# A change to a kernel

A Trainium2 kernel in raw Bass. Each change is traced through the code before it is run; then its result is given, and at the end why.

## The inputs

From the reference program:

~~~python
D_MODEL = 1024
BATCH = 1
SEQ = 256
DEPTH = 2
CTX_LEN = 256
GRID_W = 64
MLA_HEADS = 8
QK_NOPE_DIM = 64
QK_ROPE_DIM = 32
QK_HEAD_DIM = QK_NOPE_DIM + QK_ROPE_DIM
V_HEAD_DIM = 64
Q_LORA_RANK = 256
KV_LORA_RANK = 128
MLA_OUT = MLA_HEADS * V_HEAD_DIM
CONV_DIM = 512
CONV_K = 3
IN_SPLITS = [Q_LORA_RANK,
             Q_LORA_RANK + KV_LORA_RANK,
             Q_LORA_RANK + KV_LORA_RANK + QK_ROPE_DIM,
             Q_LORA_RANK + KV_LORA_RANK + QK_ROPE_DIM + CONV_DIM,
             Q_LORA_RANK + KV_LORA_RANK + QK_ROPE_DIM + 2 * CONV_DIM]
D_IN = Q_LORA_RANK + KV_LORA_RANK + QK_ROPE_DIM + 3 * CONV_DIM
KV_COL_START = Q_LORA_RANK
KV_COL_END = Q_LORA_RANK + KV_LORA_RANK + QK_ROPE_DIM
MIX_WIDTH = MLA_OUT + CONV_DIM
D_FF = 2816
N_MOD = 9
ROPE_BASE = 10000.0
EPS = 1e-6
Q_BLOCK = 128
ATTN_SCALE = 1.0 / math.sqrt(QK_HEAD_DIM)
DEPTH_2 = 1
D_MIX = D_MODEL
ML_HEADS = 4
ML_HEAD_DIM = 128
ML_WIDTH = ML_HEADS * ML_HEAD_DIM
HG_HEADS = 4
CONV_W = 3
def setup_inputs(seed=0):
    out = dict(first_inputs(seed))
    for name, value in second_inputs(seed + 1).items():
        if name != "x":
            out[name + "_2"] = value
    return out
def setup_inputs(seed=0):
    import zlib
    import numpy as np
    out = dict(_drawn_inputs(seed))
    spreads = {}
    factors = {'ctx': 3.245,
     'b_ada': 3.037,
     'q_norm_w': 8.0,
     'kv_norm_w': 8.0,
     'norm1_w_2': 2.976,
     'mlstm_norm_w_2': 14.704,
     'hgrn_lb_logits_2': 8.0,
     'hgrn_norm_w_2': 3.113,
     'norm2_w_2': 6.541}
    for name, (base, spread) in spreads.items():
        noise = np.random.default_rng([zlib.crc32(name.encode()), seed]).standard_normal(out[name].shape)
        drawn = base * np.exp(spread * noise) if base else spread * noise
        out[name] = __import__('jax').numpy.asarray(drawn.astype(out[name].dtype))
    for name, factor in factors.items():
        out[name] = (out[name] * factor).astype(out[name].dtype)
    return out
~~~

## The kernel

This version passes the check below. Parts that the changes do not touch are left out, as marked.

~~~python
from contextlib import ExitStack
import numpy as np
import concourse.bass as bass
from concourse import mybir
F32 = mybir.dt.float32
F32R = mybir.dt.float32r
U32 = mybir.dt.uint32
ACT = mybir.ActivationFunctionType
ALU = mybir.AluOpType
AX_X = mybir.AxisListType.X
P = 128
D = 1024
KC = D // P
CTX, LAT = 256, 256
# ... lines 15 to 19 left out
HEADS, NOPE, ROPE, VD = 8, 64, 32, 64
# ... lines 21 to 33 left out
MSCALE = P ** -0.5
# ... lines 35 to 53 left out
UP = FC
# ... lines 55 to 70 left out
COND_STEP = 9
def _column_steps():
    steps = {}
    for name, first in (("10", 3), ("20", 2), ("11", 2)):
# ... lines 75 to 85 left out
def _order():
    order = []
    for i in range(DEPTH):
        for n in (1, 2):
            name = f"{n}{i}"
            order += [(f"up{name}", p) for p in range(UP)]
# ... lines 92 to 95 left out
    order += [("up", j) for j in range(UP)] + [("down", j) for j in range(4 * len(GROUPS))]
    return order
ORDER = _order()
AT = {unit: at for at, unit in enumerate(ORDER)}
N_UNITS = len(ORDER)
def _columns_behind():
    behind, n = {}, 0
    for unit in ORDER:
        of, j = unit
        counts = [COLUMN_STEPS.get((of, j), 0)] if of.startswith("up") else \
            [COLUMN_STEPS.get((of, 2 * j + sub), 0) for sub in range(2)]
        behind[AT[unit]] = list(range(n, n + sum(counts)))
        n += sum(counts)
    assert n == len(COLUMNS) and COLUMNS[sum(len(behind[at]) for at in range(AT["up11", COND_STEP]))] == ("mod", 0)
    return behind
COLUMNS_BEHIND = _columns_behind()
# ... lines 112 to 117 stand in the diff
    "ml_q": lambda w, hg: 0, "ml_k": lambda w, hg: w, "hg_zf": lambda w, hg: hg + w, "hg_zb": lambda w, hg: hg + 2 * w,
    "hg_q": lambda w, hg: hg, "ml_v": lambda w, hg: 2 * w, "hg_v": lambda w, hg: hg + 3 * w,
    "ml_o": lambda w, hg: 3 * w, "hg_g": lambda w, hg: hg + 4 * w}
def build_program(nc, stream, sides_in, columns_in, cond_in, x_in, ctx2_in, params_in, consts_in, out, until=None):
    with ExitStack() as stack:
        def sb(name, shape):
# ... lines 124 to 139 left out
        small = sb("small", [P, 116])
# ... lines 141 to 146 left out
        with ExitStack() as shared:
            h_hi = shared.enter_context(nc.sbuf_tensor("h_hi", [P, KC, T], F32R))
# ... lines 149 to 155 left out
        def sem(name):
            if name not in sems:
                sems[name] = stack.enter_context(nc.semaphore(name))
            return sems[name]
# ... lines 160 to 162 left out
        def const(name, a=0, n=None, rows=P):
            first, width = CONSTS[name]
            held, first = (consts, first) if first < EARLY_CONSTS else (late, first - EARLY_CONSTS)
            return held[0:rows, first + a:first + a + (width - a if n is None else n)]
# ... lines 167 to 181 left out
        x_updated = sem("x_updated")
        UPDATES = [f"{s}{i}" for i in range(DEPTH) for s in ("ffn1", "mix", "ffn2")]
        BANKED = UPDATES + ["mix_b", "ffn_b"]
        NORMS = [(f"norm{n + 1}{i}", 3 * i + n, CTX if i == DEPTH - 1 and n == 2 else 0)
# ... lines 186 to 189 left out
        UPDATED = {name: updates for name, updates, _ in NORMS}
        START = {name: t0 for name, _, t0 in NORMS}
        OUT_BANK = (2, 3, 6, 7, 0, 1, 2, 3)
        PAIR_BANKS = ((0, 1), (2, 3), (6, 7))
# ... lines 194 to 204 left out
        DELAYED = ["norm10", "norm20", "norm30", "norm11", "norm21", "norm31"]
# ... lines 206 to 213 left out
        def raw_parts(name, kc=KC):
            return (1 if START[name] else 2) * kc + sum((1 if START[other] else 2) * KC for other in DELAYED[:DELAYED.index(name)])
        def halves(name):
            return ((1, 0, CTX), (0, CTX, T)) if START[name] == 0 else ((0, CTX, T),)
        THEN = {"norm20": ("in0", 0), "norm30": ("up20", 0), "norm11": ("up11", 0), "norm21": ("in1", 0), "norm31": ("up21", 0)}
# ... lines 219 to 221 left out
        OPERAND_AREA = {"norm10": 1, "norm20": 0, "norm30": 0, "norm11": 1, "norm21": 0, "norm31": 0, "norm_a": 0, "norm_b": 0}
        RAW_AREA = {"norm10": 0, "norm20": 1, "norm30": 1, "norm11": 0, "norm21": 1, "norm31": 1}
# ... lines 224 to 243 left out
        def raw_units(name):
            return 0 if name not in DELAYED else FIRST_RAW if name == "norm10" else RAW_UNITS
# ... lines 246 to 337 left out
        gate_h = column_slots.rearrange("p s (k t) -> p (s k) t", t=LAT)
# ... lines 339 to 366 left out
        def modulation(name, kc, which):
            if name in ("norm_a", "norm_b"):
                mod, j = mods[2], ("norm_a", "norm_b").index(name)
            else:
                mod, j = mods[int(name[5])], int(name[4]) - 1
            shift = KC * 3 * j + kc
            return scales[:, kc, which:which + 1], mod[:, shift, which:which + 1]
# ... lines 374 to 376 left out
        def _(sp):
            sp.dma_start(params[:, :], params_in).then_inc(sem("params_loaded"), 16)
            for j in range(SCALE_UNITS):
                sp.dma_start(side_raw[j], sides_in[j]).then_inc(side_full[j], 16)
            sp.dma_start(consts[:, 0:EARLY_CONSTS], consts_in[:, 0:EARLY_CONSTS]).then_inc(loaded, 16)
            for n in range(n_units):
                if n >= RING:
                    sp.wait_ge(unit_begun, n + 2 - RING)
                sp.dma_start(raw[n % RING][:, :, :], stream[n]).then_inc(unit_full[n % RING], 16)
                if n == AT["up10", 0]:
                    for j in range(X_PARTS):
                        some = slice(j * KC // X_PARTS, (j + 1) * KC // X_PARTS)
                        sp.dma_start(x[:, some, :], x_in[:, some, :]).then_inc(x_full[j], 16)
                if n == AT["up10", 1]:
                    for j in range(SCALE_UNITS, len(SIDE_UNITS)):
                        sp.dma_start(side_raw[j], sides_in[j]).then_inc(sem("shift_full"), 16)
                if n == AT["up10", 2]:
                    sp.wait_ge(sem("side_sum"), len(BATCHES))
                    sp.dma_start(late[:, 0:2 * D], cond_in[0]).then_inc(loaded, 16)
                if n == AT["up11", COND_STEP]:
                    sp.wait_ge(column_done, sums_before(FIRST_MOD))
                    sp.dma_start(late[:, 0:2 * D], cond_in[1]).then_inc(loaded, 16)
                for c in COLUMNS_BEHIND[n - 1] if n else ():
                    if c >= COLUMN_RING:
                        sp.wait_ge(column_done, sums_before(c - COLUMN_RING + 1))
                    sp.dma_start(columns_raw[c % COLUMN_RING], columns_in[c]).then_inc(column_full[c % COLUMN_RING], 16)
            for s in range(COLUMN_RING):
                sp.wait_ge(column_full[s], 16 * (-(-(len(COLUMNS) - s) // COLUMN_RING)))
# ... lines 405 to 415 stand in the diff
                sp.wait_ge(sem("stored"), 16)
        @block.tensor
        def _(pe):
            class At:
                half, turned, norms, delayed, biased = 0, 0, 0, 0, 0
            def side_sum(j):
# ... lines 422 to 426 left out
                if pos == 0 and b:
                    pe.wait_ge(sem("side_row"), b)
                    if At.delayed > 1:
                        pe.wait_ge(sem("scale_moved"), At.delayed)
# ... lines 431 to 449 left out
            def split_product(acc, half, operand, chunks, first_chunk=0, begins_unit=False, start=True, stop=True):
                pe.wait_ge(half_high, half + 1)
                buffer = At.half % 2
                hi, lo = operand
# ... lines 454 to 486 left out
            def joint_product(accs, operands, await_chunk, units=1, chunks=range(KC)):
                last, ended = [None, None], False
                for sub, kc in joint_steps(chunks):
                    if kc == 0:
                        pe.wait_ge(half_ready, At.half + sub + 1)
                    if sub == 0:
                        await_chunk("h_high", kc)
                    hi, lo = operands[sub]
# ... lines 495 to 508 left out
            def normed(t0, area=0):
                hi, lo = areas[area]
# ... lines 511 to 527 left out
            def first_unit(unit, accs, at):
                hi, lo = normed(0, RAW_AREA["norm10"])
                if unit == FIRST_RAW - 1:
                    pe.wait_ge(sem("scale_moved"), 1)
                for sub in range(2):
                    pe.wait_ge(half_high, At.half + 1)
                    buffer = At.half % 2
                    for kc in range(KC):
                        if unit == sub == 0:
                            pe.wait_ge(sem("raw_ready"), raw_parts("norm10", kc + 1))
# ... lines 538 to 543 left out
                        if unit == 1 and sub == 1 and kc == 3:
                            side_turn(1)
                        if unit == 2 and sub == 0 and kc == 3:
                            bias_sums(0, at - 2)
                        if unit == 2 and sub == 1 and kc == 3:
                            bias_turn(0)
                    if unit == 1 and sub == 0:
                        sum_squares("norm10")
                    pe.wait_ge(half_ready, At.half + 1)
                    for kc in range(KC):
                        last = nc.tensor.matmul(accs[sub], w_lo[:, buffer, kc, :], hi(kc), start=False, stop=kc == KC - 1)
                    At.half += 1
                    if unit == 1 and sub == 0:
                        spread_scale("norm10")
                        for j in range(SCALE_UNITS, len(SIDE_UNITS)):
                            side_sum(j)
                last.then_inc(sem("pair_ready"), 1)
            def raw_unit(name, unit, accs, start, marks, at):
                n, t0, k = NORM_AT[name], START[name], DELAYED.index(name)
                hi, lo = normed(start, RAW_AREA[name])
                for sub in range(2):
# ... lines 565 to 572 stand in the diff
                                last.then_inc(half_begun, 1)
                            if sub == kc == 0 and m == 1:
                                last.then_inc(unit_begun, 1)
                        if unit == 0 and sub == 1 and kc == 3:
                            spread_scale(name)
                    pe.wait_ge(half_ready, At.half + 1)
                    for kc in range(KC):
                        last = nc.tensor.matmul(accs[sub], w_lo[:, buffer, kc, :], hi(kc), start=False, stop=kc == KC - 1)
# ... lines 581 to 583 left out
                    if unit == sub == 0:
                        sum_squares(name)
                    if unit == 1 and sub == 0:
                        bias_turn(k)
                if unit == 0:
# ... lines 589 to 678 left out
            def down(name, update, hidden_before, t0, norm_after):
                before = KC * BANKED.index(update)
                operand = (lambda kc: hidden_parts(name, kc)[0][:, t0:]), (lambda kc: hidden_parts(name, kc)[1][:, t0:])
                for j in range(4 * len(GROUPS)):
# ... lines 683 to 690 left out
                    if j == 3 * len(GROUPS):
                        pe.wait_ge(x_updated, before_updates(update) + 2)
# ... lines 693 to 714 left out
            def out_product(name, update, t0, norm_after, await_chunk=None):
                for j in range(4):
# ... lines 717 to 721 left out
                    if j == 3:
                        pe.wait_ge(x_updated, before_updates(update) + 2)
# ... lines 724 to 732 left out
            def mla_and_conv(i):
# ... lines 734 to 807 left out
                pe.wait_ge(sem("roped"), 11 * i + 3 + HEADS)
                pe.wait_ge(sem("key_rope"), 1 * i + 1)
                pe.wait_ge(sem("key_moved"), 8 * i + HEADS)
# ... lines 811 to 1041 left out
        def _(act):
# ... lines 1043 to 1045 left out
            def convert(at, sub, chunks=KC):
                buffer = At.half % 2
                full_wait(act, at)
                if At.half:
                    act.wait_ge(half_begun, At.half)
                nc.scalar.activation(w_hi[:, buffer, 0:chunks, :], raw[at % RING][:, 0:chunks, sub * P:(sub + 1) * P], ACT.Copy)\
                    .then_inc(half_high, 1)
                At.half += 1
            def side(b):
# ... lines 1055 to 1057 left out
                nc.scalar.activation(side_row[:, :], bank[ROW_BANK][:, 0:UNIT], ACT.Copy).then_inc(sem("side_row"), 1)
            def cond_silu(b):
                act.wait_ge(loaded, 16 + 16 * (b + 1))
                nc.scalar.activation(late[:, 0:2 * D], late[:, 0:2 * D], ACT.Silu).then_inc(sem("cond_rows"), 1)
            def square(name, kc):
                n, t0, u = NORM_AT[name], START[name], UPDATED[name]
                if u > 0:
                    act.wait_ge(x_updated, KC * (u - 1) + kc + 1)
# ... lines 1066 to 1068 left out
            def context_norm(n):
# ... lines 1070 to 1079 left out
                if 0 <= kc < KC:
# ... lines 1081 to 1083 left out
                    nc.scalar.activation(h_hi[:, kc, 0:CTX], ctx_h[kc], ACT.Copy).then_inc(sem("ctx_high"), 1)
            def raw_high(name, kc):
                if kc == 0:
                    act.wait_ge(sem("scales_ready"), DELAYED.index(name) + 1)
                if UPDATED[name]:
                    act.wait_ge(x_updated, KC * (UPDATED[name] - 1) + kc + 1)
# ... lines 1090 to 1092 left out
            def token_factor(name):
                n, t0 = NORM_AT[name], START[name]
                act.wait_ge(sem("norm_summed"), n + 1)
                nc.scalar.activation(norm_rms[:, 0:(T - t0) // P], sum_bank(name)[:, 0:(T - t0) // P], ACT.Sqrt, bias=const("eps"),
                                     scale=1.0 / D).then_inc(sem("rms_ready"), 1)
            def token_scale(name):
                n, t0 = NORM_AT[name], START[name]
                act.wait_ge(sem("rinv_spread"), n + 1)
                nc.scalar.activation(norm_scale[:, t0:], sum_bank(name)[:, 0:T - t0], ACT.Copy).then_inc(sem("scale_moved"), 1)
            def bias_row(k):
                act.wait_ge(sem("bias_sum"), k + 1)
                nc.scalar.activation(side_row[:, :], bank[BIAS_BANK][:, 0:UNIT], ACT.Copy).then_inc(sem("bias_row"), 1)
# ... lines 1105 to 1145 left out
            def modulate(name, kc):
                hi = areas[OPERAND_AREA[name]][0]
                t0 = START[name]
                if t0 == 0 and kc < KC:
                    act.wait_ge(sem("h_scaled"), h_before(name) + kc + 1)
                    s, b = modulation(name, kc, 1)
                    own.mark(nc.scalar.activation(scaled[:, kc % N_SCALED, 0:CTX], scaled[:, kc % N_SCALED, 0:CTX], ACT.Identity, bias=b, scale=s))
                if kc > 0:
                    act.wait_ge(sem("h_lat_ready"), h_before(name) + kc)
                    own.wait(own.n - (1 if kc < KC and t0 == 0 else 0))
                    nc.scalar.activation(hi(kc - 1)[:, t0:], scaled[:, (kc - 1) % N_SCALED, t0:], ACT.Copy).then_inc(sem("h_high"), 1)
            def norm(name, squared=0, then=None):
                n, t0 = NORM_AT[name], START[name]
                nc.scalar.activation(small[:, 72:73], const("eps"), ACT.Sqrt)
# ... lines 1160 to 1162 left out
                nc.scalar.activation(norm_rms[:, 0:(T - t0) // P], bank[SUM_BANK][:, 0:(T - t0) // P], ACT.Sqrt, bias=const("eps"),
                                     scale=1.0 / D).then_inc(sem("rms_ready"), 1)
                if then is not None:
                    convert(*then)
                if not modulated(name, t0):
                    return
# ... lines 1169 to 1182 stand in the diff
                convert(AT["gate", 0], 0)
                for kc in range(ADDED, KC):
                    square("final1", kc)
                nc.scalar.activation(small[:, 72:73], const("eps"), ACT.Sqrt)
                act.wait_ge(sem("square_added"), adds_before("final1") + KC)
                nc.scalar.activation(norm_rms[:, 0:chunks], sums[:, 1, :], ACT.Sqrt, bias=eps_squared, scale=1.0 / D).then_inc(sem("rms_ready"), 1)
                act.sem_inc(sem("square_ready"), KC)
                nc.scalar.activation(norm_rms[:, chunks:2 * chunks], sums[:, 0, :], ACT.Sqrt, bias=const("eps"), scale=1.0 / D)\
# ... lines 1191 to 1195 left out
            def swiglu(name, norm_name, norm_after):
                f, t0 = FFNS.index(name), START[norm_name]
                def silu(p, j):
                    act.wait_ge(sem("pair_ready"), p + (UP * f + 1))
                    if t0:
                        for part, target in enumerate((squares[:, j, 0:t0], value_parts[p % 2])):
                            nc.scalar.activation(target, bank[PAIR_BANKS[j][part]][:, 0:t0], ACT.Copy).then_inc(sem("part_copied"), 1)
# ... lines 1203 to 1206 left out
                def delayed_silu(p=0):
                    act.wait_ge(sem("gate_scaled"), sum(raw_units(other) for other in DELAYED_FFN[:DELAYED_FFN.index(norm_name)]) + p + 1)
                    act.wait_ge(sem("bias_moved"), DELAYED.index(norm_name) + 1)
                    for which, a, b in halves(norm_name):
                        last = nc.scalar.activation(squares[:, p, a:b], squares[:, p, a:b], ACT.Silu, bias=delayed_bias[p][0][which])
# ... lines 1212 to 1214 left out
                def high(p, j):
                    act.wait_ge(sem("pair_moved"), p + (UP * f + 4))
                    nc.scalar.activation(hidden_parts(name, p)[0][:, t0:], squares[:, j, t0:], ACT.Copy).then_inc(sem("hidden_high"), 1)
                if norm_name == "norm10":
                    first_norm(*(AT[f"up{name}", p] for p in range(4)), delayed_silu)
                elif norm_name in DELAYED:
                    delayed_norm(norm_name, *(AT[f"up{name}", p] for p in range(3)))
                else:
                    convert(AT[f"up{name}", 1], 0)
                for p in range(1, UP):
                    at = AT[f"up{name}", p]
                    if p == raw_units(norm_name) - 1 and norm_name in SHORT_BORDERS:
                        convert(AT[f"up{name}", p + 1], 1)
                    if p < raw_units(norm_name):
# ... lines 1229 to 1244 stand in the diff
                    high(p - 1, (p - 1) % PAIRS)
                last = (UP - 1, (UP - 1) % PAIRS)
                down(name, norm_after, lambda: silu(*last), lambda: high(*last), then=THEN.get(norm_after))
            def down(name, norm_after, *ahead, then=None):
                for n in range(2 * 4 * len(GROUPS)):
                    if n + 1 < 2 * 4 * len(GROUPS):
                        at = AT[f"down{name}", (n + 1) // 2]
                        convert(at, (n + 1) % 2, chunks=GROUPS[(n + 1) // 2 % len(GROUPS)])
                    if n < len(ahead):
# ... lines 1254 to 1256 left out
                    if n >= 7 and (n - 7) % (2 * len(GROUPS)) < 2:
                        kc = 2 * ((n - 7) // (2 * len(GROUPS))) + (n - 7) % (2 * len(GROUPS))
                        square(norm_after, kc)
                        if norm_after in DELAYED:
                            raw_high(norm_after, kc)
                if then is not None:
                    convert(AT[then], 0)
            def out_product(name, norm_after, then=None):
# ... lines 1265 to 1273 left out
            def mla_and_conv(i):
                tag, t0 = f"mix{i}", CTX if i == DEPTH - 1 else 0
                delayed_norm(f"norm2{i}", *(AT[f"in{i}", j] for j in range(3)))
                for n in range(16):
# ... lines 1278 to 1287 left out
                    if 4 <= c < 12:
                        act.wait_ge(sem("conv_sum"), 12 * i + c - 3)
                        nc.scalar.activation(conv_in[:, c - 4, t0:], bank[IN_BANK[c]][:, 0:T - t0], ACT.Copy)\
                            .then_inc(sem("conv_moved"), 1)
                    if n == 9:
                        for j, width in ((0, QR), (1, KVR)):
                            first = t0 if j == 0 else 0
                            act.wait_ge(sem("latent_norm_sum"), 2 * i + j + 1)
                            nc.scalar.activation(latent_rms[:, j, first:], bank[j][:, 0:T - first], ACT.Sqrt, bias=const("eps"),
                                                 scale=1.0 / width).then_inc(sem("latent_rms"), 1)
# ... lines 1298 to 1303 stand in the diff
                        act.wait_ge(sem("roped"), 11 * i + 2 + j)
                        for k in range(ROPE_ROWS if t0 == 0 else 0):
                            nc.scalar.activation(q_heads[NOPE:QK, ROPE_ROWS * j + k, 0:CTX], acc[ROPE * k:ROPE * (k + 1), 0:CTX],
                                                 ACT.Copy, scale=SCALE).then_inc(sem(f"query_moved{tag}"), 1)
                    elif what == "query":
                        for s in range(2):
                            nc.scalar.activation(q_heads[0:NOPE, 2 * j + s, t0:], acc[NOPE * s:NOPE * (s + 1), 0:T - t0],
                                                 ACT.Copy, scale=SCALE).then_inc(sem(f"query_moved{tag}"), 1)
                    else:
                        nc.scalar.activation(values[:, j, :], acc[:, :], ACT.Copy).then_inc(sem(f"query_moved{tag}"), 1)
# ... lines 1314 to 1318 left out
                for n in range(len(units) + 2):
                    if n in CONV_STEPS[i]:
                        c = CONV_STEPS[i].index(n)
                        act.wait_ge(sem("conv_gated"), 4 * i + c + 1)
                        nc.scalar.activation(h_hi[:, 4 + c, t0:], squares[:, c, t0:], ACT.Copy).then_inc(sem("conv_high"), 1)
                    if n < len(units):
# ... lines 1325 to 1330 left out
                        nc.scalar.activation(probs[:, n % 3, 0:keys], bank[SCORE_BANKS[n % 3]][:, 0:keys], ACT.Exp,
                                             bias=small[:, n % 4:n % 4 + 1],
                                             accum_out=small[:, 8 + n % 4:9 + n % 4]).then_inc(sem("exp"), 1)
# ... lines 1334 to 1342 left out
            def gate_rows():
                act.wait_ge(sem("gate_abs"), 1)
                own.link(nc.scalar.activation(gate_tmp[0], gate_tmp[0], ACT.Exp, scale=-1.0))
                nc.scalar.activation(gate_tmp[0], gate_tmp[0], ACT.Ln, bias=const("ones", 0, 1)).then_inc(sem("gate_log"), 1)
# ... lines 1347 to 1368 left out
            def projections():
                act.wait_ge(sem("bound_logits"), 1)
                for k in range(2):
                    own.link(nc.scalar.activation(bounds[:, k, :, :], small[:, 56:64].rearrange("p (d c) -> p d c", d=2), ACT.Sigmoid,
                                                  scale=-1.0 if k else 1.0))
                nc.scalar.activation(small[:, 33:34], bounds[:, 0, 0, 0:1], ACT.Copy).then_inc(sem("bounds"), 1)
                for n in range(len(HALVES_B) + 2):
# ... lines 1376 to 1379 left out
                    if n - 2 in V_HALVES:
                        m = V_HALVES.index(n - 2)
                        act.wait_ge(sem("value_turned"), m + 1)
                        target, scale = (v_ml[:, :, m, 0:P], 1.0) if m < 4 else (v_hg[:, :, m % 4 * P:(m % 4 + 1) * P], MSCALE)
# ... lines 1384 to 1387 left out
                    if n in DECAY_STEPS:
                        own.wait(own.n)
                        d, pair = divmod(DECAY_STEPS.index(n), 2)
                        for cc in (2 * pair, 2 * pair + 1):
                            nc.scalar.activation(decay[d][:, cc, :], decay[d][:, cc, :], ACT.Identity, bias=bounds[:, 0, d, cc:cc + 1],
                                                 scale=bounds[:, 1, d, cc:cc + 1]).then_inc(sem("decays"), 1)
# ... lines 1394 to 1396 left out
            def hgrn():
                def blocks(a, size):
                    return a.rearrange("p h (n two b) -> p h n two b", two=2, b=size)
                for level in range(LEVELS + 1):
# ... lines 1401 to 1406 left out
                    for merged, sources, half_of, what in ((q, hg_queries, (1, 0), "query"), (k, hg_keys, (0, 1), "key")):
                        act.wait_ge(sem(f"hg_{what}_updated"), level + 1)
# ... lines 1409 to 1412 left out
                        last.then_inc(sem(f"hg_{what}_merged"), 1)
# ... lines 1414 to 1416 left out
                    if level in (1, 3, 5):
                        act.wait_ge(sem("qk_conv"), 8)
                        what = (q_ml, k_ml[:, 0:2, :], k_ml[:, 2:4, :])[level // 2]
                        nc.scalar.activation(what, what, ACT.Silu).then_inc(sem("conv_silu"), 1)
                gate_out(MH - 1)
                for hd in range(MH):
# ... lines 1423 to 1425 left out
                    nc.scalar.activation(hg_ctx_scores[:, hd % 2, :], bank[hd][:, :], ACT.Copy).then_inc(sem("hg_ctx_moved"), 1)
# ... lines 1427 to 1435 left out
                nc.scalar.activation(hg_sums, hg_sums, ACT.Sqrt, bias=const("eps"), scale=1.0 / P).then_inc(sem("hg_rms"), 1)
            def mlstm():
                act.wait_ge(sem("u_cols"), 1)
                nc.scalar.activation(small[:, 40:56], small[:, 40:56], ACT.Exp).then_inc(sem("ml_floor"), 1)
# ... lines 1440 to 1465 left out
                nc.scalar.activation(ml_sums, ml_sums, ACT.Sqrt, bias=const("eps"), scale=1.0 / P).then_inc(sem("ml_rms"), 1)
# ... lines 1467 to 1488 left out
            def high(part, hd):
                act.wait_ge(sem(f"{part}_gated"), hd + 1)
                source, chunk = (hg_out, hd) if part == "hg" else (ml_out, MH + hd)
                nc.scalar.activation(h_hi[:, chunk, CTX:], source[:, hd, :], ACT.Copy).then_inc(sem("out_high"), 1)
            def conv_ffn():
# ... lines 1494 to 1507 left out
                def high(p, j):
                    act.wait_ge(sem("product_b"), p + 4)
                    nc.scalar.activation(hidden_hi[:, p, CTX:], gate_bank[p % 2], ACT.Copy).then_inc(sem("hidden_high"), 1)
# ... lines 1511 to 1546 left out
        def _(dve):
            own = Chain(dve, "vector_own")
            class At:
                half, batches, columns = 0, 0, 0
            def convert(at, sub, chunks=KC):
                buffer = At.half % 2
                dve.wait_ge(half_high, At.half + 1)
                nc.vector.tensor_tensor(w_lo[:, buffer, 0:chunks, :], raw[at % RING][:, 0:chunks, sub * P:(sub + 1) * P],
                                        w_hi[:, buffer, 0:chunks, :].bitcast(F32), ALU.subtract).then_inc(half_ready, 1)
                At.half += 1
            def side(b):
# ... lines 1558 to 1561 left out
                bias = param("b_ada0", 2 * j, 2 * n).rearrange("p (n q) -> p n q", q=2).unsqueeze(3).broadcast_to([P, n, 2, 2])
                nc.vector.tensor_tensor(mods[0][:, 2 * j:2 * (j + n), :].rearrange("p (n q) c -> p n q c", q=2),
                                        turned, bias, ALU.add).then_inc(sem("side_done"), 1)
                At.batches = b + 1
            def columns(stage, step, ahead=False):
                n = COLUMN_STEPS.get((stage, step), 0)
                if n == 2 or (n and not ahead):
                    column(At.columns)
                    At.columns += 1
            def column(n):
# ... lines 1572 to 1574 left out
                bias = param("b_mod" if name == "mod" else f"b_{name}", j, 1)
# ... lines 1576 to 1604 left out
            def raw_low(name, kc):
                for k, (which, a, b) in enumerate(halves(name)):
                    hi, lo = (part(kc)[:, a:b] for part in areas[RAW_AREA[name]])
                    dve.wait_ge(sem("raw_high"), raw_parts(name, kc) + k + 1)
                    nc.vector.scalar_tensor_tensor(lo, x[:, kc, a:b], scales[:, kc, which:which + 1], hi.bitcast(F32), ALU.mult, ALU.subtract)\
                        .then_inc(sem("raw_ready"), 1)
            def add_square(name, kc):
                n, t0 = NORM_AT[name], START[name]
                dve.wait_ge(sem("square_ready"), KC * n + kc + 1)
                dve.wait_ge(sem("square_added"), adds_before(name) + kc - 1)
                nc.vector.tensor_tensor(square_sum[:, t0:], square_sum[:, t0:], squares[:, kc % 4, t0:], ALU.add).then_inc(sem("square_added"), 1)
# ... lines 1616 to 1619 left out
            def operand_step(name, kc):
                t0, before = START[name], h_before(name)
                hi, lo = areas[OPERAND_AREA[name]]
                if kc < KC:
                    if kc >= N_SCALED:
                        dve.wait_ge(sem("h_ready"), before + kc - N_SCALED + 1)
                    nc.vector.tensor_tensor(scaled[:, kc % N_SCALED, t0:], x[:, kc, t0:], norm_scale[:, t0:], ALU.mult)\
                        .then_inc(sem("h_scaled"), 1)
                if 1 <= kc <= KC:
                    dve.wait_ge(sem("h_scaled"), before + kc)
                    s, b = modulation(name, kc - 1, 0)
                    target = scaled[:, (kc - 1) % N_SCALED, CTX:]
                    nc.vector.tensor_scalar(target, target, s, b, ALU.mult, ALU.add).then_inc(sem("h_lat_ready"), 1)
                if kc >= 2:
                    c = kc - 2
                    dve.wait_ge(sem("h_high"), before + c + 1)
# ... lines 1636 to 1660 left out
            def delayed_norm(name, first, second, third):
                convert(first, 1)
                if At.columns:
                    dve.wait_ge(column_done, sums_before(At.columns))
# ... lines 1665 to 1673 left out
            def bias_to_rows(k):
                dve.wait_ge(sem("bias_turned"), k + 1)
                nc.vector.tensor_copy(small[:, 84:84 + 4 * FIRST_RAW], bank[BIAS_BANK][:, UNIT:UNIT + 4 * FIRST_RAW]).then_inc(sem("bias_moved"), 1)
# ... lines 1677 to 1680 left out
            def norm(name, then=None):
# ... lines 1682 to 1689 left out
                if name.startswith("final"):
                    for kc in range(KC):
                        nc.vector.scalar_tensor_tensor(x[:, kc, t0:], x[:, kc, t0:], param(name, kc, 1), factor,
                                                       ALU.mult, ALU.mult).then_inc(x_updated, 1)
                    return
                scaled_and_low(name, factor)
            def scaled_and_low(name, factor, then=None):
                before, (hi, lo) = h_before(name), areas[OPERAND_AREA[name]]
                for kc in range(KC + 2):
                    if kc < KC:
                        nc.vector.tensor_tensor(gate_h[:, kc, :], x[:, kc, CTX:], factor, ALU.mult).then_inc(sem("h_scaled"), 1)
                    if kc >= 2:
                        c = kc - 2
                        dve.wait_ge(sem("h_high"), before + c + 1)
# ... lines 1704 to 1715 left out
            def final_update(kc):
                dve.wait_ge(sem("rinv_spread"), NORM_AT["norm_a"] + 1)
                nc.vector.scalar_tensor_tensor(x[:, kc, CTX:], x[:, kc, CTX:], param("final1", kc, 1), bank[FINAL_BANK][:, 0:LAT],
                                               ALU.mult, ALU.mult).then_inc(x_updated, 1)
            def swiglu(name, norm_name):
                f, t0 = FFNS.index(name), START[norm_name]
                def product(p, j):
                    if t0:
                        gate, value = (bank[b][:, t0:] for b in PAIR_BANKS[j])
# ... lines 1725 to 1740 left out
                def delayed_product(p=0):
                    dve.wait_ge(sem("bias_moved"), DELAYED.index(norm_name) + 1)
# ... lines 1743 to 1749 left out
                def rest(p, j):
                    dve.wait_ge(sem("hidden_high"), p + (UP * f + 1))
                    hi = hidden_parts(name, p)[0]
                    nc.vector.tensor_tensor(hidden_low(name, p, t0), squares[:, j, t0:], hi[:, t0:].bitcast(F32), ALU.subtract)\
                        .then_inc(sem("hidden_ready"), 1)
                if norm_name == "norm10":
                    first_norm(*(AT[f"up{name}", p] for p in range(4)), delayed_products, delayed_product)
                elif norm_name in DELAYED:
                    delayed_norm(norm_name, *(AT[f"up{name}", p] for p in range(3)))
                else:
                    convert(AT[f"up{name}", 1], 0)
                for p in range(1, UP):
                    at = AT[f"up{name}", p]
                    if p == raw_units(norm_name) - 1 and norm_name in SHORT_BORDERS:
                        convert(AT[f"up{name}", p + 1], 1)
                    if p < raw_units(norm_name):
                        if p > 1 or norm_name != "norm10":
# ... lines 1767 to 1769 left out
                        continue
                    if p > raw_units(norm_name) or norm_name not in SHORT_BORDERS:
                        convert(at, 1)
                    if p == raw_units(norm_name):
                        delayed_products(p - 1)
                        delayed_product(p - 1)
                    else:
                        product(p - 1, (p - 1) % PAIRS)
                    columns(f"up{name}", p, True)
                    if p + 1 < UP:
                        convert(AT[f"up{name}", p + 1], 0)
                    else:
                        convert(AT[f"down{name}", 0], 0, GROUPS[0])
                    rest(p - 1, (p - 1) % PAIRS)
                    columns(f"up{name}", p)
                last = (UP - 1, (UP - 1) % PAIRS)
                return (lambda: product(*last)), (lambda: rest(*last))
            def update_chunk(name, kc, t0):
                dve.wait_ge(sem("acc_ready"), KC * BANKED.index(name) + kc + 1)
                acc = bank[OUT_BANK[kc]]
                if name in PAIRED_UPDATES:
                    tokens = x[:, kc, CTX:]
# ... lines 1792 to 1796 left out
                    last.then_inc(x_updated, 1)
# ... lines 1798 to 1803 left out
                last.then_inc(x_updated, 1)
# ... lines 1805 to 1818 left out
            def down(name, update, t0, which, j_gate, factor, norm_after, ahead=()):
                delayed = norm_after in DELAYED
                for n in range(2 * 4 * len(GROUPS)):
# ... lines 1822 to 1833 left out
                    if n == 3:
# ... lines 1835 to 1841 left out
                        if delayed:
                            delayed_factors(norm_after)
# ... lines 1844 to 1847 left out
                    if delayed and older >= 0 and older // 2 % len(GROUPS) == len(GROUPS) - 1:
                        raw_low(norm_after, 2 * (older // 2 // len(GROUPS)) + older % 2)
                    columns(f"down{name}", n)
                if norm_after == "final1":
                    convert(AT["gate", 0], 0)
                update_chunk(update, KC - 1, t0)
                if delayed:
                    for kc in (KC - 2, KC - 1):
                        raw_low(norm_after, kc)
                        add_square(norm_after, kc)
            def out_product(name, update, t0, norm_after):
                delayed = norm_after in DELAYED
                if delayed:
                    delayed_factors(norm_after)
# ... lines 1862 to 1878 stand in the diff
                    dve.wait_ge(sem("latent_sum"), 4 * i + 2 * u + 2)
                    for sub in range(2):
                        c, first = 2 * u + sub, t0 if u == 0 else 0
                        target = latent[:, c, :] if c < 3 else q_heads[:, HEADS, :]
                        own.link(nc.vector.tensor_tensor(target[:, first:], bank[c][:, 0:T - first], norm_scale[:, first:], ALU.mult))
                        dve.wait_ge(sem("bias_moved"), DELAYED.index(f"norm2{i}") + 1)
# ... lines 1885 to 1888 left out
                        last.then_inc(sem("latent_moved"), 1)
                def latent_norm(j):
                    first = t0 if j == 0 else 0
                    dve.wait_ge(sem("latent_rms"), 2 * i + j + 1)
                    own.link(nc.vector.reciprocal(latent_rinv[:, j, first:], latent_rms[:, j, first:]))
                    for c, w in ((0, param(f"q_norm{i}", 0, 1)), (1, param(f"q_norm{i}", 1, 1))) if j == 0 else \
# ... lines 1895 to 1901 stand in the diff
                        f, turned = q_heads[R, HEADS, CTX:], rope_tmp[R, 0:LAT]
                        own.mark(nc.vector.tensor_tensor(turned, bank[ROPE_BANK[0]][R, 0:LAT], const("sin")[R], ALU.mult))
                        own.link(nc.vector.tensor_tensor(f, f, const("cos")[R], ALU.mult))
# ... lines 1905 to 1911 stand in the diff
                def rope_products(j):
                    acc = bank[IN_BANK[8 + j % 4]][:, CTX - t0:T - t0]
                    dve.wait_ge(sem("head_sum"), 14 * i + j + 1)
                    own.mark(nc.vector.tensor_tensor(rope_parts[0][:, j * LAT:(j + 1) * LAT], acc, const("cos"), ALU.mult))
                    last = nc.vector.tensor_tensor(rope_parts[1][:, j * LAT:(j + 1) * LAT], acc, const("sin"), ALU.mult)
# ... lines 1917 to 1924 left out
                for n in range(17):
# ... lines 1926 to 1931 left out
                    columns(f"in{i}", n)
                    if n == 9:
                        rope(0)
# ... lines 1935 to 1937 left out
                        conv_product(n - 13)
                for n, (what, j) in enumerate(HEAD_STEPS):
                    if what == "rope":
                        rope_products(j)
                    if what == "key":
                        dve.wait_ge(sem("head_sum"), 14 * i + n + 1)
# ... lines 1944 to 1954 stand in the diff
                        nc.vector.tensor_reduce(small[:, n % 4:n % 4 + 1], bank[SCORE_BANKS[n % 3]][:, 0:keys],
                                                axis=AX_X, op=ALU.max, negate=True).then_inc(sem("negmax"), 1)
                    m = n - 2
                    if 0 <= m < len(units) and m % 2:
                        dve.wait_ge(sem("exp"), seen(i) + m + 1)
                        if m >= 5:
                            dve.wait_ge(sem("attend_sum"), seen(i) // 2 + (m - 5) // 2 + 1)
                        nc.vector.reciprocal(small[:, 16 + (m - 1) % 4:18 + (m - 1) % 4], small[:, 8 + (m - 1) % 4:10 + (m - 1) % 4])\
                            .then_inc(sem("sums_inverted"), 1)
                    m = n - 5
                    if 0 <= m < len(units) and m % 2:
# ... lines 1966 to 1971 left out
                        high = h_hi[:, hd // 2, tc * P:(tc + 1) * P]
                        own.link(nc.vector.tensor_copy(high, out_))
                        rest = h_hi[:, hd // 2, tc * P - CTX:(tc + 1) * P - CTX] if t0 else h_lo[:, hd // 2, tc * P:(tc + 1) * P]
                        nc.vector.tensor_tensor(rest, out_, high.bitcast(F32), ALU.subtract).then_inc(sem("attended"), 1)
# ... lines 1976 to 1988 left out
            def gate_rows(part):
# ... lines 1990 to 2016 left out
                else:
# ... lines 2018 to 2022 left out
                    nc.vector.memset(small[:, 39:40], 0.0).then_inc(sem("gate_rows"), 1)
# ... lines 2024 to 2088 left out
            def hgrn():
# ... lines 2090 to 2097 left out
                def update(what, level):
                    size = 1 << level
                    shape = [P, MH, LAT // (2 * size), size]
                    dve.wait_ge(sem(f"hg_{what}_merged"), level + 1)
# ... lines 2102 to 2109 left out
                    last.then_inc(sem(f"hg_{what}_updated"), 1)
# ... lines 2111 to 2348 left out
def columns(v):
    v = np.asarray(v)
    return v.reshape(-1, P).T
def lay_params(a):
    out = np.zeros((P, N_PARAMS), np.float32)
    def put(name, value, rows=P):
        first, width = PARAMS[name]
# ... lines 2356 to 2380 left out
    def put(name, value, first_row=0):
        first, _ = CONSTS[name]
# ... lines 2383 to 2408 left out
def lay_stream(a):
# ... lines 2410 to 2415 left out
    def up(name, w):
# ... lines 2417 to 2483 left out
~~~

## The check

Each version is built for the chip and then run in the instruction-level simulator with its race detector on. The run must end, and the outputs must be finite and agree with the reference within bounds. A version can fail by a data race, a semaphore race, a deadlock, NaN or inf, wrong values, a read of memory that it has not written, or a refusal by the build. The simulator fills memory that was never written with NaN and refuses most reads of bytes that still belong to an earlier tile.

## Change 1, to the kernel above

~~~diff
--- before.py
+++ after.py
@@ -112,6 +112,7 @@
 HEAD_STEPS = [("rope", 0), ("rope", 1)] + [(what, j) for j in range(HEADS // 2) for what in ("key", "query")]
 HEAD_STEPS += [("value", c) for c in range(T // P)]
 ROPE_ROWS = P // ROPE
+ROPE_WITH_KEY = {1: (0, 1), 2: (2, 3, 4), 3: (5, 6, 7)}
 def head_moves(steps, ctx_queries):
     return sum({"rope": ROPE_ROWS * ctx_queries, "key": 0, "query": 2, "value": 1}[what] for what, _ in HEAD_STEPS[:steps])
 PROJECTIONS = {
@@ -405,11 +406,10 @@
             for s in range(RING):
                 sp.wait_ge(unit_full[s], 16 * (-(-(n_units - s) // RING)))
             if until is None:
-                for part in range(2):
-                    sp.wait_ge(x_updated, KC * (UPDATED["final2"]) + 4 * (part + 1))
-                    sp.dma_start(out[:, 4 * part:4 * part + 4, :], x[:, 4 * part:4 * part + 4, CTX:])\
-                        .then_inc(sem("stored"), 16)
-                sp.wait_ge(sem("stored"), 32)
+                for first, end in ((0, 3), (3, 6), (6, 8)):
+                    sp.wait_ge(x_updated, KC * (UPDATED["final2"]) + end)
+                    sp.dma_start(out[:, first:end, :], x[:, first:end, CTX:]).then_inc(sem("stored"), 16)
+                sp.wait_ge(sem("stored"), 48)
             else:
                 sp.wait_ge(x_updated, KC * (3 * DEPTH + 1))
                 sp.dma_start(out, x[:, :, CTX:]).then_inc(sem("stored"), 16)
@@ -565,8 +565,8 @@
                     pe.wait_ge(half_high, At.half + 1)
                     buffer = At.half % 2
                     for kc in range(KC):
-                        if unit == sub == 0 and kc in (0, KC - 2, KC - 1):
-                            pe.wait_ge(sem("raw_ready"), raw_parts(name, max(kc + 1, KC - 2)))
+                        if unit == sub == 0 and (kc == 0 or kc >= KC - 3):
+                            pe.wait_ge(sem("raw_ready"), raw_parts(name, max(kc + 1, KC - 3)))
                         for m, v in enumerate((hi, lo)):
                             last = nc.tensor.matmul(accs[sub], w_hi[:, buffer, kc, :], v(kc), start=kc == m == 0, stop=False)
                             if kc == 0 and m == 0:
@@ -1169,14 +1169,18 @@
                 modulated_high(name)
             def modulated_high(name):
                 before, hi = h_before(name), areas[OPERAND_AREA[name]][0]
-                for kc in range(KC + 1):
-                    if kc < KC:
-                        act.wait_ge(sem("h_scaled"), before + kc + 1)
-                        s, b = modulation(name, kc, 0)
-                        nc.scalar.activation(gate_h[:, kc, :], gate_h[:, kc, :], ACT.Identity, bias=b, scale=s).then_inc(sem("h_lat_ready"), 1)
-                    if kc > 0:
-                        act.wait_ge(sem("h_lat_ready"), before + kc)
-                        nc.scalar.activation(hi(kc - 1)[:, CTX:], gate_h[:, kc - 1, :], ACT.Copy).then_inc(sem("h_high"), 1)
+                def high(kc):
+                    act.wait_ge(sem("h_lat_ready"), before + kc + 1)
+                    nc.scalar.activation(hi(kc)[:, CTX:], gate_h[:, kc, :], ACT.Copy).then_inc(sem("h_high"), 1)
+                for kc in range(KC):
+                    act.wait_ge(sem("h_scaled"), before + kc + 1)
+                    s, b = modulation(name, kc, 0)
+                    nc.scalar.activation(gate_h[:, kc, :], gate_h[:, kc, :], ACT.Identity, bias=b, scale=s).then_inc(sem("h_lat_ready"), 1)
+                    if kc == 0:
+                        high(0)
+                    if kc > 1:
+                        high(kc - 1)
+                high(KC - 1)
             def joined_norm():
                 chunks = (T - START["final1"]) // P
                 sums = bank[JOINED_BANK][:, 0:2 * chunks].rearrange("p (c w) -> p w c", w=2)
@@ -1229,16 +1233,23 @@
                         if p > 1 or norm_name != "norm10":
                             delayed_silu(p - 1)
                         high(p - 1, p - 1)
+                        if (name, p) == ("10", 3):
+                            cond_silu(0)
                         continue
                     if p > raw_units(norm_name) or norm_name not in SHORT_BORDERS:
                         convert(at, 1)
-                    if (name, p) in (("10", 4), ("11", COND_STEP)):
-                        cond_silu(int(name == "11"))
+                    if (name, p) == ("11", COND_STEP):
+                        cond_silu(1)
+                    early = p == raw_units(norm_name) and norm_name == "norm31"
+                    if early:
+                        convert(AT[f"up{name}", p + 1], 0)
                     if p == raw_units(norm_name):
                         delayed_silu(p - 1)
                     else:
                         silu(p - 1, (p - 1) % PAIRS)
-                    if p + 1 < UP:
+                    if early:
+                        pass
+                    elif p + 1 < UP:
                         convert(AT[f"up{name}", p + 1], 0)
                     else:
                         convert(AT[f"down{name}", 0], 0, GROUPS[0])
@@ -1298,6 +1309,8 @@
                 for n, (what, j) in enumerate(HEAD_STEPS):
                     if what == "key":
                         continue
+                    if what == "value" and j == 0:
+                        nc.scalar.activation(small[:, 72:73], const("eps"), ACT.Exp)
                     act.wait_ge(sem("head_sum"), 14 * i + n + 1)
                     acc = bank[IN_BANK[8 + n % 4]]
                     if what == "rope":
@@ -1862,17 +1875,17 @@
                 for n in range(8):
                     if n < 7 and (n or name != "out"):
                         convert(AT[name, (n + 1) // 2], (n + 1) % 2)
-                    elif n == 7 and delayed:
-                        convert(AT[THEN[norm_after]], 0)
                     if n:
                         update_chunk(update, n - 1, t0)
                     if n >= 2 and delayed:
                         raw_low(norm_after, n - 2)
                 update_chunk(update, 7, t0)
                 if delayed:
-                    for kc in (KC - 2, KC - 1):
-                        raw_low(norm_after, kc)
-                        add_square(norm_after, kc)
+                    raw_low(norm_after, KC - 2)
+                    convert(AT[THEN[norm_after]], 0)
+                    add_square(norm_after, KC - 2)
+                    raw_low(norm_after, KC - 1)
+                    add_square(norm_after, KC - 1)
             def mla_and_conv(i):
                 tag, t0 = f"mix{i}", CTX if i == DEPTH - 1 else 0
                 def delayed_latents(u=0):
@@ -1895,7 +1908,7 @@
                             ((2, param(f"kv_norm{i}")),):
                         nc.vector.scalar_tensor_tensor(latent[:, c, first:], latent[:, c, first:], w, latent_rinv[:, j, first:],
                                                        ALU.mult, ALU.mult).then_inc(sem("latent_ready"), 1)
-                def rope(r):
+                def rope(r, j=0):
                     dve.wait_ge(sem("exchanged"), 2 * i + r + 1)
                     if r == 0:
                         R = slice(NOPE, QK)
@@ -1905,7 +1918,7 @@
                         nc.vector.tensor_tensor(f, f, turned, ALU.add).then_inc(sem("roped"), 1)
                         dve.wait_ge(sem("roped"), 11 * i + 1)
                         return
-                    for hd in range(HEADS):
+                    for hd in ROPE_WITH_KEY[j]:
                         m, row = divmod(hd, ROPE_ROWS)
                         nc.vector.tensor_scalar(q_heads[NOPE:QK, hd, CTX:], bank[ROPE_BANK[1]][ROPE * row:ROPE * (row + 1), m * LAT:(m + 1) * LAT],
                                                 SCALE, None, ALU.mult).then_inc(sem("roped"), 1)
@@ -1944,11 +1957,12 @@
                         for s in range(2):
                             nc.vector.tensor_copy(k_heads[0:NOPE, 2 * j + s, :], bank[IN_BANK[8 + n % 4]][NOPE * s:NOPE * (s + 1), :])\
                                 .then_inc(sem("key_moved"), 1)
-                        if j == 1:
-                            rope(1)
-                convert(AT[f"out{i}", 0], 0)
+                        if j >= 1:
+                            rope(1, j)
                 units = attention_units(t0)
                 for n in range(len(units) + 5):
+                    if n == 2:
+                        convert(AT[f"out{i}", 0], 0)
                     if n < len(units):
                         keys = units[n][2]
                         dve.wait_ge(sem("score"), seen(i) + n + 1)
~~~

### Trace

1. The hunks, in order.
 - `ROPE_WITH_KEY` maps key steps 1, 2, 3 to heads (0,1), (2,3,4), (5,6,7).
 - The final store becomes three DMAs over chunks 0-2, 3-5, 6-7, with `stored` awaited at 48.
 - `raw_unit` waits for `raw_ready` at kc 0, 5, 6, 7 instead of 0, 6, 7.
 - `modulated_high` reorders ScalarE work on `gate_h` and `hi`.
 - `cond_silu(0)` moves from p=4 to p=3 of "10". For norm31 one ScalarE `convert` moves ahead of `delayed_silu`.
 - A dummy `Exp` writes `small[:, 72:73]`.
 - VectorE `out_product` moves `convert(AT[THEN[norm_after]], 0)` to after `raw_low(norm_after, KC - 2)`.
 - `rope(1)` is split over key steps. VectorE `convert(AT[f"out{i}", 0], 0)` moves to n==2 of attention.

2. Stores. Does each DMA read finished chunks? The waits are `KC * UPDATED["final2"] + end` with end 3, 6, 8. The printed final path increments `x_updated` once per kc, in kc order, all from VectorE. Chunk 2 is finished at +3, chunk 5 at +6 and chunk 7 at +8. Three DMAs add 48, and only the full 48 is awaited. The Trainium skill warns that intermediate counts of a shared DMA semaphore prove nothing, but none is used here. `slice(0,3)`, `slice(3,6)` and `slice(6,8)` tile all eight chunks.

3. `raw_unit` counts. At kc=0, `max(1, 5)` gives 5 chunks. At kc=1..4 there is no wait, and chunks 1..4 are covered. At kc=5, 6, 7 the waits are for 6, 7, 8. `raw_parts` doubles the count when `START[name]` is 0, and `raw_low` increments once per half, so the counts agree.

4. Does the earlier start hit a PSUM bank still in use? `OUT_BANK = (2, 3, 6, 7, 0, 1, 2, 3)`: chunk 4 sits in bank 0 and chunk 5 in bank 1. For the feed-forward units pair 0 is `((0, 1), ...)`, so sub 0 writes bank 0 and sub 1 bank 1, if unit 0 takes pair 0 (the call is left out; for "in" units the latents are read from `bank[c]`, which matches). PE starts bank 0 after `raw_low` of chunk 4. That waits on `raw_high`, which waits on `x_updated` of chunk 4, so bank 0 has been read. Bank 1 is written only in sub 1, after sub 0's kc=5 wait for chunk 5. Banks 2 and 3 (chunks 6, 7) are not in this pair. The start is therefore one chunk earlier but covered.

5. `modulated_high`, by hand. kc=0: modulate 0, `high(0)`. kc=1: modulate 1 only. kc=2: modulate 2, `high(1)`. kc=4: modulate 4, `high(3)`. kc=7: modulate 7, `high(6)`; then `high(7)`. That is eight highs in ascending order. Each waits `before + kc + 1`, which is met by its own modulation's completion, so the same-engine read is ordered. Can VectorE stall it? VectorE issues scaled chunk 3 and then waits for `h_high` of chunk 1, which needs scaled chunk 2, already issued. At kc=7 it wants high 5, needing modulate 6 and scaled 6. No cycle.

6. `cond_silu(0)` at p=3. It stands before `continue`, inside `if p < raw_units(norm_name)`, so it runs only if `FIRST_RAW` exceeds 3. If it does not, the Silu is never issued and `cond_rows` never gets its first increment, which would starve its waiters. The old p=4 call stood after `continue`, so `FIRST_RAW` is at most 4; exactly 4 is needed. The definition is left out.
 Printed lines lean both ways. `first_norm` receives four units, which could mean three raw units plus the first half of the next. On the other side, `unit == FIRST_RAW - 1` has its own wait on `scale_moved`, spelled apart from the literal `unit == 2`, which suits a fourth unit after three pairs of banks are spent. `squares` also has four slots. This stays open.

7. Assuming it runs, can `cond_silu(0)` block? It waits for `loaded` at 32. SP issues that load after unit ("up10", 2) and after `side_sum` reaches `len(BATCHES)`. PE makes those side sums before unit 0 and in unit 1, before ScalarE is at p=3. The load depends on nothing that ScalarE does later. `late[:, 0:2*D]` is written after the DMA's full count.

8. Early convert for norm31. At p equal to `raw_units`, ScalarE converts half (p+1, 0) before `delayed_silu(p-1)`. The convert waits `half_begun`, i.e. PE having begun half (p, 1). Could PE need this silu first? Halves (p,0) and (p,1) are converted earlier in ScalarE order, and VectorE converts (p,1) before `delayed_product(p-1)`, the operation that consumes the silu. With three bank pairs, unit p uses another pair than unit p-1. PE's own waits in `up` are left out, but no printed wait closes a cycle. The later `if early: pass` prevents a second convert, so `At.half` stays aligned; VectorE's order of converts is unchanged.

9. The dummy `Exp`. It writes a one-column scratch that the Sqrt warm-ups already use, from `const("eps")`, on the same engine, between ordinary instructions. No printed reader of column 72 exists. Shape, dtype and memory are legal for ScalarE.

10. VectorE `out_product`. New tail: update 7, `raw_low(6)`, convert, `add_square(6)`, `raw_low(7)`, `add_square(7)`. The convert waits `half_high`. The old convert preceded `update_chunk(6)`, so ScalarE's matching convert cannot depend on that update or a later one; moving the VectorE side later only relaxes it. PE's raw unit waits `half_ready` after its high products, whose kc=7 wait needs `raw_low(7)`, reached without any PE raw-unit result. No cycle.

11. Rope split. Key steps j=1, 2, 3 issue 2+3+3 = 8 heads, so `roped` still ends at 11 per layer. PE's `11 * i + 3 + HEADS` is met after j=3. The `exchanged` wait is already satisfied on the repeats. ScalarE waits only for `11 * i + 2 + j`, before the heads. Is `ROPE_BANK[1]` overwritten between key 1 and key 3? Head products use `IN_BANK[8 + n % 4]`; both tables are left out. Attention products follow the printed `roped` wait, which closes that later reuse.

12. Moved `convert(out, 0)`. At n==2 VectorE has reduced scores 0 and 1. No other half is converted in between in the printed lines, the `out` weights are used only after attention, and SP cannot refill that raw slot before a later unit begins. Nothing among scores 0 and 1 needs `w_lo`.

13. Weighing. No printed line yields a certain fault. The riskiest new access is the earlier PE write to banks 0 and 1, closed by `max(kc + 1, KC - 3)` together with `OUT_BANK`. Left open are `FIRST_RAW`, whose wrong value would deadlock on `cond_rows`, and `ROPE_BANK`, which could give a race. The forecast is a pass, with deadlock as the chief alternative.

Verdict before the run: it passes the check (chance of passing: 76 in 100).

### Result

The version deadlocked.

~~~text
DeadlockException: Deadlock detected!
simulate(): machine quiescent with 43 timeline(s) still parked — deadlock:
  core 0 I-1244: parked on SemWait { wait: SyncWait { sync_type: semaphore, id: 117, ant_name: Some("half_ready"), wait_mode: sem_ge_imm, wait_value: Some(9), wait_reg: None }, receive_overhead_ns: 29 }
  core 0 I-1262: parked on Devic
~~~

## Trying a fix

The first line parks on `half_ready` at 9, the ninth half, ("up10", 4) sub 0; likely PE. The I-1262 line is cut. Step 6 left `FIRST_RAW` open. Printed slots decide it: at p == `raw_units`, `delayed_silu(p - 1)` fills `squares` slot p-1, while `high` and `rest` read slot `(p - 1) % PAIRS`. `PAIR_BANKS` has three pairs, so 4 would mismatch and 3 agrees. At p=3, "10" thus skips the raw branch, and the change's `cond_silu(0)` is never issued. VectorE likely stops in `columns("up10", 3, True)`, whose sums need `cond_rows`, before its convert of (4, 0), after eight increments. A repair must issue the Silu once at p=3. The shared condition below `continue` is reached then; restoring p=4 would undo the move.

~~~diff
--- before.py
+++ after.py
@@ -1234,11 +1234,9 @@
                             delayed_silu(p - 1)
                         high(p - 1, p - 1)
-                        if (name, p) == ("10", 3):
-                            cond_silu(0)
                         continue
                     if p > raw_units(norm_name) or norm_name not in SHORT_BORDERS:
                         convert(at, 1)
-                    if (name, p) == ("11", COND_STEP):
-                        cond_silu(1)
+                    if (name, p) in (("10", 3), ("11", COND_STEP)):
+                        cond_silu(int(name == "11"))
                     early = p == raw_units(norm_name) and norm_name == "norm31"
                     if early:
~~~

Each Silu is now issued once, giving `cond_rows` its first increment. SP queues the condition load before unit 3, whose raw data ScalarE has already converted, so the wait for `loaded` at 32 cannot close a cycle. The main risk is a second fault hidden by this early stop: the early norm31 convert, the split rope or the left-out bank tables. The traced counts of those parts favour a pass. Chance of passing: 80 in 100.

The patched version passed the check.

The run bears out the cause and the cure: moved behind `continue`, the call at p=3 is reached, so `FIRST_RAW` is below 4. The stall inside `columns` and the value of `PAIRS` remain guesses at left-out lines. The patch keeps the earlier Silu, but ahead of `delayed_silu(2)` rather than after `high`, so that Silu now also waits behind `loaded`. The other hunks passed only together, and nothing was run on a chip.

## Why change 1 failed

A wait whose increment is never issued cannot end; the rule follows from the code. The Trainium skill's page on debugging hangs lists unsatisfiable semaphore waits as a cause, so a chip would hang too (not run). Before the change, p=4 lay past the raw branch for any `FIRST_RAW` up to 4, so the call did not depend on its exact value.

The trace in hindsight. Step 6 stood at the right line and named the right consequence, then left `FIRST_RAW` open. It took `unit == FIRST_RAW - 1` beside a literal `unit == 2` as a sign of a fourth raw unit; different spelling proves nothing.

More printed code pointed to 3. `first_unit` sums and turns the bias at unit 2, with `bias_sums(0, at - 2)` and `bias_turn(0)`. `for name, first in (("10", 3), ...` appears to start the columns of "10" at 3, and the printed `columns(f"up{name}", p, True)` comes only after the `continue`. The old call allowed 3 as well as 4, yet the new place required exactly 4.

Step 7 then examined whether the call could block "assuming it runs", which was the point in doubt. The possible `ROPE_BANK` race of steps 11 and 13 did not show: the patched version keeps those lines, and the race detector did not object.

To carry over. When a call that increments a semaphore is moved into a conditional branch, such as one ending in `continue`, check that its own index condition and the branch's bound can hold together, using the neighbouring schedule tables, before asking whether the call can block.
